# A change to a kernel

A Trainium2 kernel in Tile for eight cores. Each change is traced through the code before it is run; then its result is given, and at the end why.

## The inputs

From the reference program:

~~~python
D_MODEL = 1024
BATCH = 1
SEQ = 256
DEPTH = 1
MIX_WIDTH = D_MODEL
MOBA_HEAD_DIM = 64
MOBA_WIDTH = MIX_WIDTH // 2
MOBA_HEADS = MOBA_WIDTH // MOBA_HEAD_DIM
MOBA_BLOCK = 256
MOBA_TOPK = 3
MOBA_Q_CHUNK = 64
GDN_HEAD_DIM = 128
GDN_WIDTH = MIX_WIDTH - MOBA_WIDTH
GDN_HEADS = GDN_WIDTH // GDN_HEAD_DIM
GDN_CONV = 4
GDN_CHUNK = 64
N_GROUPS = 4
EXPERTS_PER_GROUP = 8
EXPERT_TOPK = 2
EXPERT_FF = D_MODEL // 4
RMS_EPS = 1e-6
IN_SPLITS = (MOBA_WIDTH, MOBA_WIDTH, MOBA_WIDTH, 3 * GDN_WIDTH, GDN_WIDTH, GDN_HEADS, GDN_HEADS)
IN_PROJ_WIDTH = 3 * MOBA_WIDTH + 4 * GDN_WIDTH + 2 * GDN_HEADS
kernel_name = 'hybrid_moba_gdn_hmoe'
_drawn_inputs = setup_float32
def setup_float32(seed: int = 0) -> dict:
    key = jax.random.key(0)
    ks = jax.random.split(key, 16)
    f32 = jnp.float32
    D = D_MODEL
    x = jax.random.normal(ks[0], (BATCH, SEQ, D), f32)
    attn_norm = 1.0 + 0.02 * jax.random.normal(ks[1], (DEPTH, D), f32)
    w_in = jax.random.normal(ks[2], (DEPTH, D, IN_PROJ_WIDTH), f32) * D ** -0.5
    conv_w = jax.random.normal(ks[3], (DEPTH, GDN_CONV, 3 * GDN_WIDTH), f32) * GDN_CONV ** -0.5
    A_log = jnp.log(jax.random.uniform(ks[4], (DEPTH, GDN_HEADS), f32, 1.0, 16.0))
    dt = jnp.exp(jax.random.uniform(ks[5], (DEPTH, GDN_HEADS), f32, np.log(1e-3), np.log(1e-1)))
    dt_bias = dt + jnp.log(-jnp.expm1(-dt))
    gdn_norm = 1.0 + 0.02 * jax.random.normal(ks[6], (DEPTH, GDN_HEAD_DIM), f32)
    w_out = jax.random.normal(ks[7], (DEPTH, MIX_WIDTH, D), f32) * MIX_WIDTH ** -0.5
    ffn_norm = 1.0 + 0.02 * jax.random.normal(ks[8], (DEPTH, D), f32)
    w_group = jax.random.normal(ks[9], (DEPTH, D, N_GROUPS), f32) * D ** -0.5
    w_router = jax.random.normal(ks[10], (DEPTH, D, N_GROUPS * EXPERTS_PER_GROUP), f32) * D ** -0.5
    w_gate = jax.random.normal(ks[11], (DEPTH, N_GROUPS, EXPERTS_PER_GROUP, D, EXPERT_FF), f32) * D ** -0.5
    w_up = jax.random.normal(ks[12], (DEPTH, N_GROUPS, EXPERTS_PER_GROUP, D, EXPERT_FF), f32) * D ** -0.5
    w_down = jax.random.normal(ks[13], (DEPTH, N_GROUPS, EXPERTS_PER_GROUP, EXPERT_FF, D), f32) * EXPERT_FF ** -0.5
    final_norm = 1.0 + 0.02 * jax.random.normal(ks[14], (D,), f32)
    return {'x': x, 'attn_norm': attn_norm, 'w_in': w_in, 'conv_w': conv_w, 'A_log': A_log,
            'dt_bias': dt_bias, 'gdn_norm': gdn_norm, 'w_out': w_out, 'ffn_norm': ffn_norm,
            'w_group': w_group, 'w_router': w_router, 'w_gate': w_gate, 'w_up': w_up,
            'w_down': w_down, 'final_norm': final_norm}
def setup_float32(seed=0):
    import zlib
    import numpy as np
    out = dict(_drawn_inputs(seed))
    spreads = {}
    factors = {'gdn_norm': 3.486, 'final_norm': 8.219, 'ffn_norm': 3.303}
    for name, (base, spread) in spreads.items():
        noise = np.random.default_rng([zlib.crc32(name.encode()), seed]).standard_normal(out[name].shape)
        drawn = base * np.exp(spread * noise) if base else spread * noise
        out[name] = __import__('jax').numpy.asarray(drawn.astype(out[name].dtype))
    for name, factor in factors.items():
        out[name] = (out[name] * factor).astype(out[name].dtype)
    return out
def setup_inputs():
    return {k: jnp.asarray(v).astype(jnp.bfloat16) for k, v in setup_float32(0).items()}
~~~

## The kernel

This version passes the check below. Parts that the changes do not touch are left out, as marked.

~~~python
import contextlib
import ml_dtypes
import numpy as np
import concourse.bass as bass
from concourse import mybir
F32 = mybir.dt.float32
BF = mybir.dt.bfloat16
FH = mybir.dt.float16
OP = mybir.AluOpType
AF = mybir.ActivationFunctionType
AX = mybir.AxisListType
ET = mybir.EngineType
GROUP = [list(range(8))]
NEG = -1.0e30
CAP = 32
EPS = 1e-6
OFF = 512.0
def input_shard_spec():
    return {
        "w_gate": (None, ("core_a", "core_b"), "hbm", None, None),
        "w_up": (None, ("core_a", "core_b"), "hbm", None, None),
        "w_down": (None, ("core_a", "core_b"), "hbm", None, None),
    }
def _const_tables():
    r = np.arange(128)
    p, f = r[:, None], r[None, :]
    cols = {}
    cols["m8"] = ((p // 8 == f // 8) & (p < f)).astype(np.float32)
# ... lines 29 to 32 left out
    cols["upper_s"] = (p < f) + OFF * (p == f)
    cols["iota"] = np.broadcast_to(np.arange(CAP, dtype=np.float32)[None, :], (128, CAP))
    cols["tok4"] = (p % 32 == f % 32).astype(np.float32)
    for tt in range(2):
        cols[f"sel{tt}"] = (p % 16 + 16 * tt == r[None, :32]).astype(np.float32)
    off, at, parts = {}, 0, []
    for k, v in cols.items():
# ... lines 40 to 43 left out
def kernel(tc, ins, outs):
# ... lines 45 to 48 left out
    ctab = nc.inline_tensor(carr)
    def mm(o, l, r, start=True, stop=True, tp=None):
        t.matmul(o, lhsT=l, rhs=r, start=start, stop=stop, tile_position=tp)
    with tc.sbuf_pool(name="sb", bufs=1) as sb, contextlib.ExitStack() as es:
        def T(name, shape, dt=F32):
            return sb.tile(shape, dt, name=name)
        id_ = T("id_", [128, 128], BF)
        id16 = T("id16", [128, 128], FH)
        g16 = T("g16", [128, 128], FH)
        ident = id_[:]
        x_nat = T("x_nat", [128, 2, 1024], BF)
        ct = T("ct", list(carr.shape), BF)
        vec = T("vec", [16, 128], BF)
        w_k = T("w_k", [128, 8, 128], BF)
        w_q = T("w_q", [128, 8, 128], BF)
        w_v = T("w_v", [128, 8, 128], BF)
        w_n = T("w_n", [128, 8, 128], BF)
        w_ab = T("w_ab", [128, 8, 2, 4], BF)
        w_a2 = T("w_a2", [128, 8, 2, 1], BF)
        w_m = T("w_m", [128, 8, 128], BF)
        adr = T("adr", [128, 2, 4], BF)
        gnr = T("gnr", [128, 64], BF)
        wr = T("wr", [128, 8, 36], BF)
        w_row = T("w_row", [128, 1024], BF)
        w_o = T("w_o", [128, 8, 128], BF)
        x_sl = T("x_sl", [128, 2, 128], BF)
        wgu = T("wgu", [128, 4, 8, 512], BF)
        wd = T("wd", [128, 4, 2, 1024], BF)
        fin = T("fin", [128, 256], BF)
        xv = ins["x"][0].rearrange("(t p) d -> t p d", p=128)
        w_in = ins["w_in"][0].rearrange("(k p) c -> p k c", p=128)
        wov = ins["w_out"][0].rearrange("(a r p) c -> a p r c", a=2, p=64)
        fnv = ins["final_norm"].rearrange("(q c) -> q c", q=4)
        def wload(eng, dst, off, n):
            eng.dma_start(out=dst, in_=w_in[:, :, bass.ds(off, n)])
        cvs = T("cvs", [4, 1536], BF)
        ones = T("ones", [128, 128], BF)
        ones32 = T("ones32", [128, 128])
        nhalf = T("nhalf", [128, 2])
        phalf = T("phalf", [128, 2])
        idz = T("idz", [128, 256])
        id32 = idz[:, 0:128]
        raws = {nm: T("raw_" + nm, [128, 260], FH) for nm in ("gk", "gq", "gv")}
        with tc.manual_schedule(engines={ET.SP, ET.Activation, ET.Pool, ET.DVE}):
            v.memset(ones[:], 1.0)
            v.memset(ones32[:], 1.0)
            v.memset(nhalf[:], -0.5)
            v.memset(phalf[:], 0.5)
            for nm in raws:
                v.memset(raws[nm][:, 0:4], 0.0)
            v.memset(idz[:, 128:256], 0.0)
            nc.scalar.dma_start(out=x_nat[:, 0], in_=xv[0])
            wload(nc.scalar, w_ab[:].rearrange("p k a b -> p k (a b)"), 3584, 8)
            nc.scalar.dma_start(out=x_nat[:, 1], in_=xv[1])
            nc.scalar.dma_start(out=vec[0:8], in_=ins["attn_norm"][0].rearrange("(k p) -> k p", p=128))
            nc.gpsimd.affine_select(out=id_[:], in_=ones[:], pattern=[[1, 128]], compare_op=OP.is_equal, fill=0.0, base=0, channel_multiplier=-1)
            nc.gpsimd.dma_start(out=cvs[:], in_=ins["conv_w"][0])
            nc.gpsimd.dma_start(out=adr[:, 0], in_=ins["A_log"][0:1, :].partition_broadcast(128))
            nc.gpsimd.dma_start(out=adr[:, 1], in_=ins["dt_bias"][0:1, :].partition_broadcast(128))
            g.tensor_copy(id32, ident)
            g.tensor_copy(id16[:], ident)
            g.tensor_scalar(g16[:], ident, -1.0, 0.0, OP.mult, OP.add)
            pid_v = nc.vector.partition_id()
            half = pid_v % 2
            pidj = T("pidj", [128, 1])
            v.tensor_copy(pidj[:], ones32[:, bass.ds(half * 64, 1)])
            pid_g = nc.gpsimd.partition_id()
            pid = nc.sync.partition_id()
            h128 = (pid // 2) * 128
            head = pid_g // 2
            wload(nc.sync, w_k[:], 2048 + h128, 128)
            wload(nc.sync, w_q[:], 1536 + h128, 128)
            wload(nc.sync, w_v[:], 2560 + h128, 128)
            wload(nc.sync, w_n[:, :, 64:128], 3072 + pid * 64, 64)
            wload(nc.sync, w_n[:, :, 0:64], 1024 + pid * 64, 64)
            nc.sync.dma_start(out=ct[:], in_=ctab[:, :])
            nc.sync.dma_start(out=gnr[:], in_=ins["gdn_norm"][0:1, bass.ds((pid % 2) * 64, 64)].partition_broadcast(128))
            nc.sync.dma_start(out=vec[8:16], in_=ins["ffn_norm"][0].rearrange("(k p) -> k p", p=128))
            wload(nc.sync, w_m[:, :, 0:64], pid * 64, 64)
            wload(nc.sync, w_m[:, :, 64:128], 512 + pid * 64, 64)
            nc.sync.dma_start(out=wr[:, :, 0:4], in_=ins["w_group"][0].rearrange("(k p) c -> p k c", p=128))
            nc.sync.dma_start(out=wr[:, :, 4:36], in_=ins["w_router"][0].rearrange("(k p) c -> p k c", p=128))
            nc.sync.dma_start(out=w_row[0:64], in_=ins["w_out"][0][bass.ds(pid * 64, 64), :])
            nc.sync.dma_start(out=w_row[64:128], in_=ins["w_out"][0][bass.ds(512 + pid * 64, 64), :])
            nc.sync.dma_start(out=x_sl[:], in_=ins["x"][0].rearrange("(t p) d -> p t d", p=128)[:, :, bass.ds(pid * 128, 128)])
            for a in range(2):
                nc.sync.dma_start(out=w_o[64 * a : 64 * a + 64], in_=wov[a][:, :, bass.ds(pid * 128, 128)])
            for e in range(4):
                nc.sync.dma_start(out=wgu[:, e, :, 0:256], in_=ins["w_gate"][0, 0, e].rearrange("(k p) f -> p k f", p=128))
                nc.sync.dma_start(out=wgu[:, e, :, 256:512], in_=ins["w_up"][0, 0, e].rearrange("(k p) f -> p k f", p=128))
            for e in range(3):
                nc.sync.dma_start(out=wd[:, e], in_=ins["w_down"][0, 0, e].rearrange("(k p) d -> p k d", p=128))
        def C(name, a=0, n=None):
            o, w = coff[name]
            return ct[:, o + a : o + (n if n is not None else w)]
        def pow_(o, i, e=nhalf):
            g.tensor_tensor(o, i, e[:, 0 : i.shape[1]], OP.pow)
        psA = tc.psum_pool(name="ps", bufs=1)
        es.enter_context(tc.manual_schedule(engines={ET.PE, ET.Activation, ET.DVE, ET.Pool}))
        with psA as ps:
            def P(name, shape=None, dt=F32, tag="b"):
                return ps.tile(shape or [128, 512], dt, name=name, tag=tag, bufs=5 if tag == "b" else 1)
            def warmup(n, name):
                p = P(name, tag="kk")
                for _ in range(n):
                    mm(p[:, 0:128], ones[:], ones[:])
            warm = T("warm", [128, 1])
            s.activation(warm[:], ones32[:, 0:1], AF.Tanh)
            warmup(22, "wu0")
            cv = T("cv", [4, 3, 128], BF)
            g.tensor_copy(cv[:], cvs[:].rearrange("p (i c) -> p i c", i=3)[:, :, bass.ds(head * 128, 128)])
            ssx = T("ssx", [128, 3])
            junk = T("junk", [128, 2, 1024], BF)
            v.scalar_tensor_tensor(junk[:, 0], x_nat[:, 0], 1.0 / 1024, x_nat[:, 0], OP.mult, OP.mult, accum_out=ssx[:, 0:1])
            s.activation(junk[:, 1, 0:512], x_nat[:, 1, 0:512], AF.Square, scale=1.0 / 32, accum_out=ssx[:, 1:2])
            v.scalar_tensor_tensor(junk[:, 1, 512:1024], x_nat[:, 1, 512:1024], 1.0 / 1024, x_nat[:, 1, 512:1024], OP.mult, OP.mult, accum_out=ssx[:, 2:3])
            xh = T("xh", [128, 8, 256], FH)
            pvec = P("pvec", [128, 64], BF, tag="h0")
            xTp = [P(f"xTp{i}", [128, 2, 256], BF) for i in range(4)]
            anf = T("anf", [128, 8])
            vf = T("vf", [128, 12])
            KO = (2, 0, 3, 1, 6, 4, 7, 5)
            for tt in range(2):
                for i in range(8):
                    k = KO[i] if tt else i
                    t.transpose(xTp[k // 2][:, k % 2, tt * 128 : tt * 128 + 128], x_nat[:, tt, k * 128 : k * 128 + 128], ident)
                    if tt == 1 and i == 0:
                        t.transpose(pvec[:, 0:8], vec[0:8], id_[0:8, 0:8])
                        for c in range(3):
                            t.transpose(pvec[:, 8 + 4 * c : 12 + 4 * c], cv[:, c], id_[0:4, 0:4])
                        s.activation(anf[:], pvec[:, 0:8], AF.Copy)
            rx = T("rx", [128, 2])
            g.tensor_tensor(ssx[:, 1:2], ssx[:, 1:2], ssx[:, 2:3], OP.add)
            g.tensor_scalar(ssx[:, 0:2], ssx[:, 0:2], EPS, 0.0, OP.add, OP.add)
            pow_(rx[:], ssx[:, 0:2])
            g.tensor_copy(w_a2[:], w_ab[:, :, :, bass.ds(head, 1)])
            rx8 = T("rx8", [128, 2])
            adf = T("adf", [128, 2, 1])
            dr = T("dr", [128, 2, 128])
            def mkh(k):
                if (k // 2) % 2:
                    v.tensor_scalar(xh[:, k], xTp[k // 2][:, k % 2], anf[:, k : k + 1], None, OP.mult)
                else:
                    s.activation(xh[:, k], xTp[k // 2][:, k % 2], AF.Copy, scale=anf[:, k : k + 1])
            for k in KO:
                mkh(k)
            DG = T("DG", [128, 12, 128], BF)
            s.activation(vf[:], pvec[:, 8:20], AF.Copy)
            for tt in range(2):
                v.tensor_scalar(dr[:, tt], id32, rx[:, tt : tt + 1], None, OP.mult)
            def mkdg(e, i):
                if e is v:
                    for j in range(4 * i, 4 * i + 4):
                        v.tensor_scalar(DG[:, j], ident, vf[:, j : j + 1], None, OP.mult)
                else:
                    e.tensor_tensor(DG[:, 4 * i : 4 * i + 4], ident.unsqueeze(1).to_broadcast([128, 4, 128]), vf[:, 4 * i : 4 * i + 4].unsqueeze(2).to_broadcast([128, 4, 128]), OP.mult)
            mkdg(v, 1)
            mkdg(g, 0)
            def projT(p, w, ks_=range(8)):
                for i in ks_:
                    k = KO[i]
                    mm(p[:, 0:256], w[:, k], xh[:, k], start=i == 0, stop=i == 7)
            RB = T("RB", [128, 256])
            pab = [P(f"pab{i}", tag=f"h{i}") for i in range(2)]
            pgk = P("pgk")
            g.tensor_copy(adf[:], adr[:, :, bass.ds(head, 1)])
            pdu = P("pdu", tag="kk")
            rbp = P("rbp", tag="kk")
            def dum(n):
                for _ in range(n):
                    mm(pdu[:, 0:256], ident, x_nat[:, 0, 0:256])
            HS = [slice(0, 128), slice(128, 256)]
            dum(2)
            for k in range(8):
                projT(pgk, w_k, [k])
                if k < 3:
                    dum(1)
                for tt in range(2):
                    mm(pab[tt][:, 0:2], xh[:, KO[k], HS[tt]], w_a2[:, KO[k], :, 0], start=k == 0, stop=k == 7)
            for tt in range(2):
                mm(rbp[:, HS[tt]], ones32[:], dr[:, tt])
            eA = T("eA", [128, 1])
            s.activation(eA[:], adf[:, 0], AF.Exp)
            for tt in range(2):
                s.activation(RB[:, HS[tt]], rbp[:, HS[tt]], AF.Copy)
            fnt = T("fnt", [128, 16])
            fnf = fnt[:, 8:16]
            i8 = T("i8", [128, 128], BF)
            tk32 = T("tk32", [128, 128])
            mA = T("mA", [128, 2])
            g.tensor_scalar(mA[:], eA[:].to_broadcast([128, 2]), -1.0, 0.0, OP.mult, OP.add)
            nk = T("nk", [128, 2])
            fk = T("fk", [128, 2])
            def rawv(nm, p, c=slice(0, 256)):
                v.tensor_tensor(raws[nm][:, 4 + c.start : 4 + c.stop], p[:, c], RB[:, c], OP.mult)
            def conv(nm, i, p, c=slice(0, 256)):
                for j in range(4):
                    mm(p[:, 0 : c.stop - c.start], DG[:, 4 * i + j], raws[nm][:, 1 + j + c.start : 1 + j + c.stop], start=j == 0, stop=j == 3)
            aa = T("aa", [128, 2, 2])
            er = T("er", [128, 2, 2])
            for tt in range(2):
                v.tensor_scalar(aa[:, tt], pab[tt][:, 0:2], rx[:, tt : tt + 1], None, OP.mult)
            v.tensor_scalar(er[:, 1], aa[:, :, 0], adf[:, 1], 0.0, OP.add, OP.max)
            v.scalar_tensor_tensor(er[:, 0], er[:, 1], -2.0, aa[:, :, 0], OP.mult, OP.add)
            pgq = P("pgq")
            projT(pgq, w_q, range(3))
            pck = [P(f"pck{i}") for i in range(2)]
            thk = T("thk", [128, 256])
            ks = T("a_gk", [128, 256])
            for tt in range(2):
                rawv("gk", pgk, HS[tt])
            for tt in range(2):
                conv("gk", 1, pck[tt], HS[tt])
            projT(pgq, w_q, range(3, 8))
            pgv = P("pgv")
            projT(pgv, w_v)
            tb = T("tb", [128, 2])
            gm = T("gm", [128, 2, 2])
            s.activation(gm[:, 0], er[:, 0], AF.Exp, bias=adf[:, 1])
            for tt in range(2):
                s.activation(thk[:, HS[tt]], pck[tt][:, 0:128], AF.Tanh, scale=0.5)
                v.scalar_tensor_tensor(ks[:, HS[tt]], thk[:, HS[tt]], 1.0, pck[tt][:, 0:128], OP.add, OP.mult)
            s.activation(gm[:, 1], er[:, 1], AF.Exp, scale=mA[:, 0:1])
            s.activation(tb[:], aa[:, :, 1], AF.Tanh, scale=0.5)
            dec = T("dec", [128, 2])
            g.tensor_scalar(dec[:], gm[:, 0], 1.0, 0.0, OP.add, OP.add)
            g.tensor_tensor(dec[:], dec[:], mA[:], OP.pow)
            dd = T("dd", [128, 2, 128])
            rawv("gq", pgq)
            for tt in range(2):
                v.tensor_scalar(dd[:, tt], id32, dec[:, tt : tt + 1], gm[:, 1, tt : tt + 1], OP.mult, OP.mult)
            rawv("gv", pgv)
            bsel = T("bsel", [128, 2])
            g.tensor_scalar(bsel[:], tb[:], 1.0, 0.5, OP.add, OP.mult)
            mkdg(g, 2)
            kk = P("kk", tag="kk")
            kd = [kk[:, 0:128], kk[:, 128:256]]
            rg = P("rg")
            rg0 = P("rg0", tag="h0")
            zv = T("zv", [128, 2, 128])
            st = {"mv": zv}
            for tt in range(2):
                mm(kd[tt], ks[:, HS[tt]], ks[:, HS[tt]])
            mm(rg0[:, HS[0]], ones32[:], dd[:, 0])
            mm(rg[:, HS[1]], ones32[:], dd[:, 1])
            pcq = P("pcq")
            conv("gq", 0, pcq)
            pnat = P("pnat")
            def pn(tt, ks_=range(8)):
                for k in ks_:
                    mm(pnat[:, HS[tt]], xh[:, k, HS[tt]], w_n[:, k, 0:128], start=k == 0, stop=k == 7)
            early = {
                "Pa": lambda: pn(0, range(4)),
                "Pb": lambda: pn(0, range(4, 8)),
                "Pe": lambda: pn(1, range(4)),
                "Pf": lambda: pn(1, range(4, 8)),
                "Mz": lambda: projT(st["m"], w_m, range(4)),
                "e01": lambda: v.tensor_tensor_scan(E[:, 128:256], rg[:, 128:256], idz[:, 128:256], E[:, 127:128], OP.mult, OP.add),
                "M0": lambda: projT(st["m"], w_m, range(4, 6)),
                "M1": lambda: projT(st["m"], w_m, range(6, 8)),
            }
            SCHED = ["Pa Pb Pe Pf", "e01 Mz M0 M1", "c", "ff", "es q2 n128", "n32", "cv", "wc0 q3", "v2 m", "m2", "sk nd1", "s0 s1 s2", "zv0", "nd0 s3", "s4 k01 nd", "k0 vt", "k1 nn", "zv1 z1", "z2 k2", "k3 k4", "k5", "w0", "w1 pt", "w2", "pv w3", "", "wc2 xs", "", ""]
            for n in SCHED[0].split():
                early[n]()
            st["m"] = P("pm")
            E = T("E", [128, 384])
            Nh = [T(f"Nh{i}", [128, 128], FH) for i in range(2)]
            v.tensor_tensor_scan(E[:, 0:128], rg0[:, 0:128], id32, 0.0, OP.mult, OP.add)
            jd = T("jd", [128, 2, 128])
            for tt in range(2):
                v.scalar_tensor_tensor(jd[:, tt], kd[tt], 4 * EPS, id32, OP.add, OP.mult, accum_out=nk[:, tt : tt + 1])
            v.reciprocal(fk[:], nk[:])
            v.tensor_tensor_scan(E[:, 256:384], rg[:, 128:256], id32, 0.0, OP.mult, OP.add)
            v.tensor_tensor(fk[:], bsel[:], fk[:], OP.mult)
            v.scalar_tensor_tensor(Nh[0][:], kd[0], fk[:, 0:1], E[:, 0:128], OP.mult, OP.mult)
            v.scalar_tensor_tensor(Nh[1][:], kd[1], fk[:, 1:2], E[:, 256:384], OP.mult, OP.mult)
            i16 = id16[:]
            N8, N8T, IN8T, N32T, N128T = [None] * 2, [None] * 2, [None] * 2, [None] * 2, [None] * 2
            ntp = P("ntp", [128, 256], FH)
            for i in range(2):
                t.transpose(ntp[:, HS[i]], Nh[i][:], i16)
                tl = T(f"ns{i}", [128, 5, 128], FH)
                N8[i], N8T[i], IN8T[i], N32T[i], N128T[i] = (tl[:, j] for j in range(5))
                v.tensor_tensor(N8[i], Nh[i][:], C("m8"), OP.mult)
            for i in range(2):
                v.tensor_tensor(N8T[i], ntp[:, HS[i]], C("m8T"), OP.mult)
            for i in range(2):
                v.tensor_tensor(IN8T[i], i16, N8T[i], OP.subtract)
# ... lines 337 to 339 left out
            N = T("N", [128, 128])
# ... lines 341 to 346 left out
            PQ = T("PQ", [128, 384])
# ... lines 348 to 354 left out
            def f_q2():
                th = T("th_gq", [128, 256])
                s.activation(th[:], pcq[:, 0:256], AF.Tanh, scale=0.5)
                v.scalar_tensor_tensor(qs[:], th[:], 1.0, pcq[:, 0:256], OP.add, OP.mult)
            def f_q3():
                qsq = T("qsq", [128, 256])
                s.activation(qsq[:], qs[:], AF.Square)
                st["qsq"] = qsq
            def f_cv():
                st["cv"] = P("pcv")
                conv("gv", 2, st["cv"])
            def f_v2():
                th = T("th_gv", [128, 256])
                s.activation(th[:], st["cv"][:, 0:256], AF.Tanh, scale=0.5)
                v.scalar_tensor_tensor(vs[:], th[:], 1.0, st["cv"][:, 0:256], OP.add, OP.mult)
            def f_zv(tt):
                return lambda: s.activation(zv[:, tt], pnat[:, HS[tt]], AF.Copy, scale=rx[:, tt : tt + 1])
            def f_es():
                g.tensor_tensor(Es[:, 0], E[:, 0:128], id32, OP.subtract)
                g.tensor_tensor(Es[:, 1], E[:, 256:384], id32, OP.subtract)
            def f_z1():
                zt = T("zt", [128, 2, 64])
                s.activation(zt[:], zv[:, :, 64:128], AF.Tanh, scale=0.5)
                gnf = T("gnf", [128, 64])
                g.tensor_scalar(gnf[:], gnr[:], 0.5, 0.0, OP.mult, OP.add)
                g.tensor_tensor(zg[:], zv[:, :, 64:128], gnf[:].unsqueeze(1).to_broadcast([128, 2, 64]), OP.mult)
                st["zt"] = zt
            def f_z2():
                v.scalar_tensor_tensor(zg[:], st["zt"][:], 1.0, zg[:], OP.add, OP.mult)
            def f_m():
                s.activation(qT[:], st["m"][0:64, 0:256], AF.Copy)
            def f_m2():
                v.tensor_tensor(kT[:], st["m"][64:128, 0:256], RB[64:128], OP.mult)
            def f_qk(b):
                def f():
                    if b == 0:
                        st["qk"] = P("qk")
                    p = st["qk"]
                    if b < 3:
                        mm(p[:, b * 128 : b * 128 + 128], ks[:, (b // 2) * 128 : (b // 2) * 128 + 128], qs[:, ((b + 1) // 2) * 128 : ((b + 1) // 2) * 128 + 128])
                    else:
                        for tt in range(2):
                            mm(p[:, 384 + tt : 385 + tt], st["qsq"][:, tt * 128 : tt * 128 + 128], ones32[:, 0:1])
                return f
            def f_qk2():
                p = st["qk"]
                v.tensor_scalar(eq[:], p[:, 384:386], 128 * EPS / 4, 128 * EPS * EPS, OP.mult, OP.add)
                v.scalar_tensor_tensor(PQ[:, 0:256], p[:, 0:256], fk[:, 0:1], E[:, 0:256], OP.mult, OP.mult)
            def f_qk3():
                v.scalar_tensor_tensor(PQ[:, 256:384], st["qk"][:, 256:384], fk[:, 1:2], E[:, 256:384], OP.mult, OP.mult)
            def f_vt():
                p = P("vtp")
                for tt in range(2):
                    t.transpose(p[:, tt * 128 : tt * 128 + 128], vs[:, tt * 128 : tt * 128 + 128], id32)
                for tt in range(2):
                    s.activation(vn[:, tt], p[:, tt * 128 : tt * 128 + 128], AF.Copy, scale=sk[:, tt : tt + 1])
            def f_sc(b):
                def f():
                    if b == 0:
                        st["sc"] = P("sc")
                    sc = st["sc"]
                    q, k = (b + 1) // 2, b // 2
                    o = sc[:, b * 128 : b * 128 + 128]
                    mm(o, qT[:, q * 128 : q * 128 + 128], kT[:, k * 128 : k * 128 + 128], stop=b == 1)
                    if b != 1:
                        mm(o, ident, C("causal"), start=False)
                return f
            def f_sc2():
                sc = st["sc"]
                mx = T("mx", [128, 2])
                v.tensor_reduce(mx[:, 0:1], sc[:, 0:128], AX.X, OP.max)
                v.tensor_reduce(mx[:, 1:2], sc[:, 128:384], AX.X, OP.max)
                nmx = T("nmx", [128, 2])
                v.scalar_tensor_tensor(nmx[:], mx[:], -0.125, rx[:], OP.mult, OP.mult)
                st["nmx"] = nmx
            def f_sc3():
                sc = st["sc"]
                nmx = st["nmx"]
                pe_ = T("pe_", [128, 384])
                rs = T("rs", [128, 2])
                s.activation(pe_[:, 0:128], sc[:, 0:128], AF.Exp, bias=nmx[:, 0:1], scale=rx8[:, 0:1], accum_out=rs[:, 0:1])
                s.activation(pe_[:, 128:384], sc[:, 128:384], AF.Exp, bias=nmx[:, 1:2], scale=rx8[:, 1:2], accum_out=rs[:, 1:2])
                rr = T("rr", [128, 2])
                st["pe"], st["rr"], st["rs"] = pe_, rr, rs
            def f_pt():
                ptp = P("ptp")
                for b in range(3):
                    t.transpose(ptp[:, b * 128 : b * 128 + 128], st["pe"][:, b * 128 : b * 128 + 128], id32)
                pT = T("pT", [128, 384])
                s.activation(pT[:], ptp[:, 0:384], AF.Copy)
                st["pT"] = pT
                v.reciprocal(st["rr"][:], st["rs"][:])
            def f_pv():
                pT, mv, rr = st["pT"], st["mv"], st["rr"]
                p = P("pam")
                mm(p[:, 0:64], pT[:, 0:128], mv[:, 0, 0:64])
                mm(p[:, 64:128], pT[:, 128:256], mv[:, 0, 0:64], stop=False)
                mm(p[:, 64:128], pT[:, 256:384], mv[:, 1, 0:64], start=False)
                for tt in range(2):
                    v.tensor_scalar(nat[:, tt, 0:64], p[:, tt * 64 : tt * 64 + 64], rr[:, tt : tt + 1], None, OP.mult)
            wrw = T("wrw", [128, 8, 72], BF)
            wrh, wrl = wrw[:, :, 0:36], wrw[:, :, 36:72]
# ... lines 457 to 459 left out
            def f_wc0():
                wrf = T("wrf", [128, 8, 36])
                g.tensor_tensor(wrf[:], wr[:], fnf.unsqueeze(2).to_broadcast([128, 8, 36]), OP.mult)
                g.tensor_copy(wrh, wrf[:])
                g.tensor_tensor(wrl, wrf[:], wrh, OP.subtract)
                g.tensor_copy(wsl[:].rearrange("p a b -> p (a b)").unsqueeze(1), wrw[:, bass.ds(pid_g, 1)])
            wrT = T("wrT", [128, 8, 128], BF)
            def f_wc1(a):
                def f():
                    p = P(f"wrp{a}", [128, 2, 128], BF)
                    for k in range(2):
                        t.transpose(p[:, k], w_row[:, (2 * a + k) * 128 : (2 * a + k) * 128 + 128], ident)
                    s.activation(wrT[:, 2 * a : 2 * a + 2], p[:], AF.Copy)
                return f
            def f_xs():
                p2 = P("xsp", [128, 1024], BF)
                for tt in range(2):
                    t.transpose(p2[:, tt * 128 : tt * 128 + 128], x_sl[:, tt], ident)
                s.activation(xsT[:], p2[:, 0:256], AF.Copy)
            def f_wc2():
                p = P("wcp")
                for k in range(8):
                    mm(p[:, 0:72], wrT[:, k], wrw[:, k], start=k == 0, stop=k == 7)
                v.tensor_reduce(Wc[:], p[:, 0:72].rearrange("p (a b) -> p b a", a=2), AX.X, OP.add)
            def f_nd():
                v.scalar_tensor_tensor(N[:], kk[:, 256:384], fk[:, 0:1], E[:, 128:256], OP.mult, OP.mult)
            def f_nn():
                p = P("nnp")
                t.transpose(p[:, 0:128], N[:], id32)
                s.activation(Nn[:], p[:, 0:128], AF.Copy)
            def f_nd2(i):
                def f():
                    v.scalar_tensor_tensor(Nd[:, i], kd[i], fk[:, i : i + 1], Es[:, i], OP.mult, OP.mult)
                    g.tensor_copy(Ns[i][:], Nd[:, i])
                    g.tensor_tensor(Nl[i][:], Nd[:, i], Ns[i][:], OP.subtract)
                return f
            def f_c():
                g.tensor_scalar(rx8[:], rx[:], 0.125, 0.0, OP.mult, OP.add)
                g.tensor_scalar(i8[:], ident, 0.125, 0.0, OP.mult, OP.add)
                g.tensor_copy(tk32[:], C("tok4"))
            def f_sk():
                g.tensor_scalar(sk[:], nk[:], 1.0 / 16, 0.0, OP.mult, OP.add)
                pow_(sk[:], sk[:], phalf)
            def f_ff():
                p = P("pvec3", [128, 64], BF)
                t.transpose(p[:, 0:16], vec[:], id_[0:16, 0:16])
                s.activation(fnt[:], p[:, 0:16], AF.Copy)
            def f_n32():
                for i in range(2):
                    v.tensor_tensor(N32T[i], ntp[:, HS[i]], C("m32T"), OP.mult)
            def f_n128():
                for i in range(2):
                    v.tensor_tensor(N128T[i], ntp[:, HS[i]], C("m128T"), OP.mult)
            def f_k01():
                mm(kk[:, 256:384], ks[:, HS[0]], ks[:, HS[1]])
            items = {
                "cv": f_cv, "v2": f_v2, "vt": f_vt, "sk": f_sk, "q2": f_q2, "q3": f_q3, "es": f_es, "n32": f_n32, "n128": f_n128,
# ... lines 517 to 522 left out
            def filler():
                if fill:
                    for f in fill.pop(0):
                        f()
            def evac(name, p, i, neg=False):
                a = T(f"{name}_{i}", [128, 256], FH)
                if i == 0:
                    if neg:
                        v.tensor_scalar(a[:], p[:, 0:256], -1.0, None, OP.mult)
                    else:
                        v.tensor_copy(a[:], p[:, 0:256])
                else:
                    s.activation(a[:], p[:, 0:256], AF.Copy, scale=-1.0 if neg else 1.0)
                return a[:, 0:128], a[:, 128:256]
            S, Pt, X = [0, 0], [0, 0], [0, 0]
# ... lines 538 to 557 left out
            for lv, NT in (("a", N32T), ("b", N128T)):
                M, Q = [0, 0], [0, 0]
# ... lines 560 to 579 left out
            R, Z = [0, 0], [0, 0]
            def rmm(i):
                p = P(f"pr{i}", tag=f"h{i}")
                mm(p[:, 0:128], g16[:], i16, stop=False)
                mm(p[:, 0:128], i16, X[i][1], start=False, stop=False)
                mm(p[:, 0:128], Ns[i][:], X[i][1], start=False, stop=False)
                mm(p[:, 0:128], Nl[i][:], X[i][1], start=False)
                R[i] = T(f"R{i}", [128, 128], FH)
                if i == 0:
                    v.tensor_scalar(R[i][:], p[:, 0:128], -1.0, None, OP.mult)
                else:
                    s.activation(R[i][:], p[:, 0:128], AF.Copy, scale=-1.0)
            def zmm(i):
                p = P(f"pz{i}", tag=f"h{i}")
                mm(p[:, 0:128], i16, X[i][0], stop=False)
                mm(p[:, 0:128], R[i][:], X[i][0], start=False)
                Z[i] = T(f"Z{i}", [128, 128])
                if i == 0:
                    v.tensor_copy(Z[i][:], p[:, 0:128])
                else:
                    s.activation(Z[i][:], p[:, 0:128], AF.Copy)
            rmm(0)
            filler()
# ... lines 603 to 614 left out
            TT = T("TT", [128, 128])
            s.activation(TT[:], ptt[:, 0:128], AF.Copy, scale=-1.0)
            pu1 = P("pu1", tag="kk")
            mm(pu1[:, 0:128], Z[1][:], vn[:, 1], stop=False)
            filler()
# ... lines 620 to 629 left out
            for tt in range(2):
                c = slice(tt, tt + 1)
                s.activation(jo[:, tt], po[tt][:, 0:128], AF.Square, scale=128.0**-0.5, accum_out=so[:, c])
                v.tensor_tensor(so[:, c], so[:, c], eq[:, c], OP.add)
                pow_(ro[:, c], so[:, c])
# ... lines 635 to 644 left out
            for tt in range(2):
                o = pl[:, tt * 64 : tt * 64 + 36]
                t.transpose(pmx[tt][:, 0:128], nat[:, tt], id32)
                v.tensor_copy(mixf[:, HS[tt]], pmx[tt][:, 0:128])
                s.activation(mix[tt][:], pmx[tt][:, 0:128], AF.Copy)
            for tt in range(2):
                o = pl[:, tt * 64 : tt * 64 + 36]
                mm(o, xsT[:, HS[tt]], wsl[:, 0], stop=False)
                mm(o, xsT[:, HS[tt]], wsl[:, 1], start=False, stop=False)
                mm(o, mixf[:, HS[tt]], Wc[:], start=False)
            v.tensor_copy(part[:].rearrange("p (a b) -> p a b", a=2), pl[:, 0:128].rearrange("p (a b) -> p a b", a=2)[:, :, 0:36])
            mixa = [T(f"mixa{i}", [128, 8, 128], BF) for i in range(2)]
# ... lines 657 to 664 left out
            def dummy(n, name):
                p = P(name, tag="kk")
                for _ in range(n):
                    mm(p[:, 0:256], ident, xh[:, 0])
            ncap = T("ncap", [128, 1])
            v.memset(ncap[:], -float(CAP))
            iota = T("iota", [128, CAP])
            v.tensor_scalar(iota[:], C("iota"), OFF, None, OP.add)
            dummy(6, "dm0")
            ppad = P("ppad", tag="kk")
            PAD = 16
            for _ in range(PAD):
                mm(ppad[:, 0:8], ident, ident[:, 0:8])
            x2n = [T(f"x2n{i}", [128, 128], BF) for i in range(2)]
            ssp = T("ssp", [128, 2])
            jk2 = T("jk2", [128, 2, 128])
            for tt in range(2):
                px = P(f"px{tt}", tag=f"h{tt}")
                mm(px[:, 0:128], ident, x_sl[:, tt], stop=False)
                for k in range(8):
                    mm(px[:, 0:128], mixa[tt][:, k], w_o[:, k], start=False, stop=k == 7)
                if tt == 0:
                    v.tensor_copy(x2n[tt][:], px[:, 0:128])
                else:
                    s.activation(x2n[tt][:], px[:, 0:128], AF.Copy)
                s.activation(jk2[:, tt], px[:, 0:128], AF.Square, scale=1.0 / 32, accum_out=ssp[:, tt : tt + 1])
            s.activation(wd[0:1, 3, 0, 0:1], x2n[1][0:1, 0:1], AF.Copy)
            nc.sync.dma_start(out=wd[:, 3], in_=ins["w_down"][0, 0, 3].rearrange("(k p) d -> p k d", p=128))
            nc.sync.dma_start(out=fin[:], in_=bass.AP(fnv.tensor, fnv.offset, [[256, 4], [0, 32], [1, 256]]))
# ... lines 694 to 702 left out
        with tc.psum_pool(name="pm", bufs=8) as pm:
            def PM(name, shape=None, dt=F32):
                return pm.tile(shape or [128, 512], dt, name=name, tag="m")
            pdm = PM("dm1")
            for _ in range(8):
                mm(pdm[:, 0:256], ident, xh[:, 0])
            yp = [[None] * 2, [None] * 2]
            def resid(tt):
                for hf in range(2):
                    yp[tt][hf] = PM(f"yp{tt}{hf}")
                    mm(yp[tt][hf][:].rearrange("p (r c) -> p r c", r=4), i8[:], x2a[tt][:, hf * 4 : hf * 4 + 4], stop=False)
            resid(0)
            L = T("L", [128, 2, 36])
# ... lines 716 to 748 left out
            G = T("G", [128, 2, 4, CAP], BF)
            iob = iota[:].unsqueeze(1).to_broadcast([128, 8, CAP])
            def onehot(src):
                v.tensor_tensor(G[:].rearrange("p a e c -> p (a e) c"), iob, src.unsqueeze(2).to_broadcast([128, 8, CAP]), OP.is_equal)
# ... lines 753 to 755 left out
            pos = T("pos", [128, 8])
            s.activation(pcs[:], pq[:, 0:4], AF.Relu, bias=ncap[:], accum_out=ovf[:])
            s.activation(pos[:], pp[:, 0:8], AF.Copy)
            oall = nc.alloc_registers("over")
            oregs = {r.engine: r for r in oall}
            def load_over(eng):
                nc.reg_load(oregs[eng], ovf[0:1, 0:1].bitcast(mybir.dt.int32))
# ... lines 763 to 772 left out
            def TS(name, *args):
                if name not in shared:
                    shared[name] = T(name, *args)
                return shared[name]
            def experts(tag, first):
# ... lines 778 to 787 left out
                for q in range(4):
                    if q % 2:
                        for k in (2 * q, 2 * q + 1):
                            s.activation(xg[:, k], pg[q][:, (k % 2) * 128 : (k % 2) * 128 + 128], AF.Copy, scale=fnf[:, k : k + 1])
                    else:
                        v.tensor_tensor(xg[:, 2 * q : 2 * q + 2], pg[q][:, 0:256].rearrange("p (a c) -> p a c", a=2), fnf[:, 2 * q : 2 * q + 2].unsqueeze(2).to_broadcast([128, 2, 128]), OP.mult)
# ... lines 794 to 804 left out
                if first:
                    v.tensor_tensor(sh[:], sh[:], r2[:].unsqueeze(2).to_broadcast([128, 2, 37]), OP.mult)
                    s.activation(ex[:], sh[:], AF.Exp)
                    load_over(ET.DVE)
                    load_over(ET.Activation)
# ... lines 810 to 820 left out
                W = TS("W", [128, 2, 4, CAP], BF)
                WT = TS("WT", [128, 2, 128], BF)
                pt = PM("pT" + tag, [128, 1024], BF)
                for m in range(2):
                    s.activation(th[:, HS[m]], ph[m][:, 0:128], AF.Tanh, scale=rsl[:])
                def chain(m):
                    v.scalar_tensor_tensor(th[:, HS[m]], th[:, HS[m]], 1.0, ph[m][:, 0:128], OP.add, OP.mult)
                    v.tensor_tensor(hid[:, HS[m]], th[:, HS[m]], ph[m][:, 128:256], OP.mult)
                pd = []
                def down(m, hf):
                    if m == 0:
                        pd.append(PM(f"pd{tag}{hf}"))
                    for e in range(4):
                        mm(pd[hf][32 * e : 32 * e + 32, :], hT[:, m, 32 * e : 32 * e + 32], wd[:, e, m, hf * 512 : hf * 512 + 512], start=m == 0, stop=m == 1, tp=(0, 32 * e))
                chain(0)
                t.transpose(pt[:, HS[0]], hid[:, HS[0]], ident)
                s.activation(hT[:, 0], pt[:, HS[0]], AF.Copy)
                chain(1)
                if first:
                    resid(1)
                down(0, 0)
                t.transpose(pt[:, HS[1]], hid[:, HS[1]], ident)
                s.activation(hT[:, 1], pt[:, HS[1]], AF.Copy)
                if first:
                    v.tensor_tensor(wle[:], ex[:, :, bass.ds(pid_v * 4 + 4, 4)], den[:].unsqueeze(2).to_broadcast([128, 2, 4]), OP.mult)
# ... lines 846 to 849 left out
                for tt in range(2):
                    t.transpose(pw[:, HS[tt]], W[:, tt].rearrange("p e c -> p (e c)"), ident)
                down(1, 0)
                down(1, 1)
# ... lines 854 to 915 left out
~~~

## The check

Each version is built for the chip and then run in the instruction-level simulator with its race detector on. The run must end, and the outputs must be finite and agree with the reference within bounds. A version can fail by a data race, a semaphore race, a deadlock, NaN or inf, wrong values, a read of memory that it has not written, or a refusal by the build. The simulator fills memory that was never written with NaN and refuses most reads of bytes that still belong to an earlier tile. Tile gives a tile its slot at its first write; tiles of one tag take their slots in the order in which the code first writes them, while other ready work may be reordered; a deadlock over slots is found when the kernel is built. The race detector takes semaphore waits and drains, with what follows from them, as order. Queue order serves between TensorE's matmuls and transposes, except in the row-tile case below; on another engine it does not order a compute instruction's write after an earlier compute instruction's read, whatever the distance. It also counts as data races, when nothing orders them, two engines on one PSUM bank and 32-partition quadrant, reads included; two matmuls from different row tiles of one tiling mode into one bank and quadrant; and two Pool instructions in which different Q7 cores both read or both write the same 16 partitions, the cores being counted from each operand's start partition. A wait on an engine's compute instruction covers its earlier compute instructions. Most reads of SBUF or PSUM bytes last written under another tensor's name are refused, padding included.

## Change 1, to the kernel above

~~~diff
--- before.py
+++ after.py
@@ -98,9 +98,9 @@
                 v.memset(raws[nm][:, 0:4], 0.0)
             v.memset(idz[:, 128:256], 0.0)
             nc.scalar.dma_start(out=x_nat[:, 0], in_=xv[0])
-            wload(nc.scalar, w_ab[:].rearrange("p k a b -> p k (a b)"), 3584, 8)
             nc.scalar.dma_start(out=x_nat[:, 1], in_=xv[1])
             nc.scalar.dma_start(out=vec[0:8], in_=ins["attn_norm"][0].rearrange("(k p) -> k p", p=128))
+            wload(nc.scalar, w_ab[:].rearrange("p k a b -> p k (a b)"), 3584, 8)
             nc.gpsimd.affine_select(out=id_[:], in_=ones[:], pattern=[[1, 128]], compare_op=OP.is_equal, fill=0.0, base=0, channel_multiplier=-1)
             nc.gpsimd.dma_start(out=cvs[:], in_=ins["conv_w"][0])
             nc.gpsimd.dma_start(out=adr[:, 0], in_=ins["A_log"][0:1, :].partition_broadcast(128))
@@ -160,8 +160,7 @@
             ssx = T("ssx", [128, 3])
             junk = T("junk", [128, 2, 1024], BF)
             v.scalar_tensor_tensor(junk[:, 0], x_nat[:, 0], 1.0 / 1024, x_nat[:, 0], OP.mult, OP.mult, accum_out=ssx[:, 0:1])
-            s.activation(junk[:, 1, 0:512], x_nat[:, 1, 0:512], AF.Square, scale=1.0 / 32, accum_out=ssx[:, 1:2])
-            v.scalar_tensor_tensor(junk[:, 1, 512:1024], x_nat[:, 1, 512:1024], 1.0 / 1024, x_nat[:, 1, 512:1024], OP.mult, OP.mult, accum_out=ssx[:, 2:3])
+            s.activation(junk[:, 1], x_nat[:, 1], AF.Square, scale=1.0 / 32, accum_out=ssx[:, 1:2])
             xh = T("xh", [128, 8, 256], FH)
             pvec = P("pvec", [128, 64], BF, tag="h0")
             xTp = [P(f"xTp{i}", [128, 2, 256], BF) for i in range(4)]
@@ -174,11 +173,11 @@
                     t.transpose(xTp[k // 2][:, k % 2, tt * 128 : tt * 128 + 128], x_nat[:, tt, k * 128 : k * 128 + 128], ident)
                     if tt == 1 and i == 0:
                         t.transpose(pvec[:, 0:8], vec[0:8], id_[0:8, 0:8])
+                        v.tensor_copy(anf[:], pvec[:, 0:8])
+                    if tt == 1 and i == 3:
                         for c in range(3):
                             t.transpose(pvec[:, 8 + 4 * c : 12 + 4 * c], cv[:, c], id_[0:4, 0:4])
-                        s.activation(anf[:], pvec[:, 0:8], AF.Copy)
             rx = T("rx", [128, 2])
-            g.tensor_tensor(ssx[:, 1:2], ssx[:, 1:2], ssx[:, 2:3], OP.add)
             g.tensor_scalar(ssx[:, 0:2], ssx[:, 0:2], EPS, 0.0, OP.add, OP.add)
             pow_(rx[:], ssx[:, 0:2])
             g.tensor_copy(w_a2[:], w_ab[:, :, :, bass.ds(head, 1)])
@@ -186,24 +185,24 @@
             adf = T("adf", [128, 2, 1])
             dr = T("dr", [128, 2, 128])
             def mkh(k):
-                if (k // 2) % 2:
+                if (k // 2) % 2 or k == 5:
                     v.tensor_scalar(xh[:, k], xTp[k // 2][:, k % 2], anf[:, k : k + 1], None, OP.mult)
                 else:
                     s.activation(xh[:, k], xTp[k // 2][:, k % 2], AF.Copy, scale=anf[:, k : k + 1])
-            for k in KO:
-                mkh(k)
+            for i in range(8):
+                mkh(KO[i])
+                if i == 2:
+                    v.tensor_copy(vf[:], pvec[:, 8:20])
             DG = T("DG", [128, 12, 128], BF)
-            s.activation(vf[:], pvec[:, 8:20], AF.Copy)
             for tt in range(2):
                 v.tensor_scalar(dr[:, tt], id32, rx[:, tt : tt + 1], None, OP.mult)
             def mkdg(e, i):
-                if e is v:
+                if e is s:
                     for j in range(4 * i, 4 * i + 4):
-                        v.tensor_scalar(DG[:, j], ident, vf[:, j : j + 1], None, OP.mult)
+                        s.activation(DG[:, j], ident, AF.Copy, scale=vf[:, j : j + 1])
                 else:
                     e.tensor_tensor(DG[:, 4 * i : 4 * i + 4], ident.unsqueeze(1).to_broadcast([128, 4, 128]), vf[:, 4 * i : 4 * i + 4].unsqueeze(2).to_broadcast([128, 4, 128]), OP.mult)
-            mkdg(v, 1)
-            mkdg(g, 0)
+            mkdg(s, 1)
             def projT(p, w, ks_=range(8)):
                 for i in ks_:
                     k = KO[i]
@@ -218,25 +217,27 @@
                 for _ in range(n):
                     mm(pdu[:, 0:256], ident, x_nat[:, 0, 0:256])
             HS = [slice(0, 128), slice(128, 256)]
+            def abp(k):
+                for tt in range(2):
+                    mm(pab[tt][:, 0:2], xh[:, KO[k], HS[tt]], w_a2[:, KO[k], :, 0], start=k == 0, stop=k == 7)
             dum(2)
             for k in range(8):
                 projT(pgk, w_k, [k])
                 if k < 3:
                     dum(1)
-                for tt in range(2):
-                    mm(pab[tt][:, 0:2], xh[:, KO[k], HS[tt]], w_a2[:, KO[k], :, 0], start=k == 0, stop=k == 7)
             for tt in range(2):
                 mm(rbp[:, HS[tt]], ones32[:], dr[:, tt])
+            for k in range(8):
+                abp(k)
             eA = T("eA", [128, 1])
             s.activation(eA[:], adf[:, 0], AF.Exp)
-            for tt in range(2):
-                s.activation(RB[:, HS[tt]], rbp[:, HS[tt]], AF.Copy)
             fnt = T("fnt", [128, 16])
             fnf = fnt[:, 8:16]
             i8 = T("i8", [128, 128], BF)
             tk32 = T("tk32", [128, 128])
             mA = T("mA", [128, 2])
             g.tensor_scalar(mA[:], eA[:].to_broadcast([128, 2]), -1.0, 0.0, OP.mult, OP.add)
+            mkdg(g, 0)
             nk = T("nk", [128, 2])
             fk = T("fk", [128, 2])
             def rawv(nm, p, c=slice(0, 256)):
@@ -244,30 +245,36 @@
             def conv(nm, i, p, c=slice(0, 256)):
                 for j in range(4):
                     mm(p[:, 0 : c.stop - c.start], DG[:, 4 * i + j], raws[nm][:, 1 + j + c.start : 1 + j + c.stop], start=j == 0, stop=j == 3)
+            for tt in range(2):
+                v.tensor_tensor(raws["gk"][:, 4 + tt * 128 : 132 + tt * 128], pgk[:, HS[tt]], rbp[:, HS[tt]], OP.mult)
             aa = T("aa", [128, 2, 2])
             er = T("er", [128, 2, 2])
-            for tt in range(2):
+            tb = T("tb", [128, 2])
+            gm = T("gm", [128, 2, 2])
+            for tt in range(2):
+                s.activation(er[:, 0, tt : tt + 1], pab[tt][:, 0:1], AF.Abs, scale=rx[:, tt : tt + 1], bias=adf[:, 1])
                 v.tensor_scalar(aa[:, tt], pab[tt][:, 0:2], rx[:, tt : tt + 1], None, OP.mult)
+            s.activation(gm[:, 0], er[:, 0], AF.Exp, scale=-1.0)
             v.tensor_scalar(er[:, 1], aa[:, :, 0], adf[:, 1], 0.0, OP.add, OP.max)
-            v.scalar_tensor_tensor(er[:, 0], er[:, 1], -2.0, aa[:, :, 0], OP.mult, OP.add)
+            for tt in range(2):
+                s.activation(RB[:, HS[tt]], rbp[:, HS[tt]], AF.Copy)
             pgq = P("pgq")
             projT(pgq, w_q, range(3))
             pck = [P(f"pck{i}") for i in range(2)]
             thk = T("thk", [128, 256])
             ks = T("a_gk", [128, 256])
             for tt in range(2):
-                rawv("gk", pgk, HS[tt])
-            for tt in range(2):
                 conv("gk", 1, pck[tt], HS[tt])
+            for tt in range(2):
+                s.activation(thk[:, HS[tt]], pck[tt][:, 0:128], AF.Tanh, scale=0.5)
+                v.scalar_tensor_tensor(ks[:, HS[tt]], thk[:, HS[tt]], 1.0, pck[tt][:, 0:128], OP.add, OP.mult)
             projT(pgq, w_q, range(3, 8))
+            kk = P("kk", tag="kk")
+            kd = [kk[:, 0:128], kk[:, 128:256]]
+            for tt in range(2):
+                mm(kd[tt], ks[:, HS[tt]], ks[:, HS[tt]])
             pgv = P("pgv")
             projT(pgv, w_v)
-            tb = T("tb", [128, 2])
-            gm = T("gm", [128, 2, 2])
-            s.activation(gm[:, 0], er[:, 0], AF.Exp, bias=adf[:, 1])
-            for tt in range(2):
-                s.activation(thk[:, HS[tt]], pck[tt][:, 0:128], AF.Tanh, scale=0.5)
-                v.scalar_tensor_tensor(ks[:, HS[tt]], thk[:, HS[tt]], 1.0, pck[tt][:, 0:128], OP.add, OP.mult)
             s.activation(gm[:, 1], er[:, 1], AF.Exp, scale=mA[:, 0:1])
             s.activation(tb[:], aa[:, :, 1], AF.Tanh, scale=0.5)
             dec = T("dec", [128, 2])
@@ -281,18 +288,14 @@
             bsel = T("bsel", [128, 2])
             g.tensor_scalar(bsel[:], tb[:], 1.0, 0.5, OP.add, OP.mult)
             mkdg(g, 2)
-            kk = P("kk", tag="kk")
-            kd = [kk[:, 0:128], kk[:, 128:256]]
             rg = P("rg")
             rg0 = P("rg0", tag="h0")
             zv = T("zv", [128, 2, 128])
             st = {"mv": zv}
-            for tt in range(2):
-                mm(kd[tt], ks[:, HS[tt]], ks[:, HS[tt]])
+            pcq = P("pcq")
+            conv("gq", 0, pcq)
             mm(rg0[:, HS[0]], ones32[:], dd[:, 0])
             mm(rg[:, HS[1]], ones32[:], dd[:, 1])
-            pcq = P("pcq")
-            conv("gq", 0, pcq)
             pnat = P("pnat")
             def pn(tt, ks_=range(8)):
                 for k in ks_:
~~~

### Trace

1. The diff, in order.
 - The `w_ab` DMA moves behind `x_nat[:, 1]` and `vec[0:8]` on the ScalarE queue.
 - One `Square` over all 1024 columns replaces the ScalarE/VectorE split. `ssx[:, 2:3]` and its Pool add go.
 - `anf` is copied by VectorE, and the three `cv` transposes move from i == 0 to i == 3 (`pvec`, tag h0).
 - `mkh` gives k = 5 to VectorE. `vf` is copied by VectorE after the third `mkh`.
 - `mkdg` gets a ScalarE form, used for DG[4:8]. `mkdg(g, 0)` moves behind `mA`.
 - The `pab` matmuls become `abp(k)`, after `rbp`.
 - The gk product reads `pgk` and `rbp` directly. The `RB` copies come later.
 - `er[:, 0]` comes from ScalarE `AF.Abs`. `tb` and `gm` are made earlier.
 - `kk` is written before `pgv`, and `pcq` before `rg0` and `rg`.

2. Is `w_ab` landed when read? Its reader is `g.tensor_copy(w_a2[:], w_ab[:, :, :, bass.ds(head, 1)])`, on the same tile name. The tile dependency makes Pool wait for the DMA's completion, so the place on the queue only affects time. No issue.

3. Does the sum of squares keep its value? (x/32)² is x²/1024, accumulated over 1024 columns into `ssx[:, 1:2]`. The Pool step reads only `ssx[:, 0:2]`, and both columns are written by accumulators. Column 2 now has no writer and no reader. `junk[:, 1]` has shape [128, 1024], as does its input. Same value.

4. `pvec`: at tt = 1, i = 0 the PE writes columns 0:8 and VectorE copies them to `anf`. At i = 3 the PE writes 8:12, 12:16 and 16:20 of the same bank. Could that write meet the VectorE read? Both are accesses to one tile, and Tile orders a same-bank pair of engines, so the transposes follow the copy. The copy needs nothing later than the i = 0 transpose, so there is no cycle. `vf` then reads 8:20, all twelve columns written. Closed.

5. `xTp[2]` holds k = 4, read by ScalarE, and k = 5, now read by VectorE. The Trainium skill's PSUM page counts two readers on one bank and quadrant as a collision. Both reads are on one tile, so Tile's bank tracking orders them. All eight `xh` planes are written: 2, 3, 5, 6, 7 by VectorE and 0, 1, 4 by ScalarE.

6. DG: `s.activation(DG[:, j], ident, AF.Copy, scale=vf[:, j : j + 1])` for j = 4 to 7 gives the same diagonals, with a [128,1] fp32 scale. `conv("gk", 1, …)` reads 4 to 7. `conv("gq", 0, …)` reads 0 to 3, from `mkdg(g, 0)`, now behind `mA`. Pool reaches it after `eA`, which needs only `adf`, copied earlier on Pool. No wait runs backwards.

7. Tags kk and h0. In kk the order is wu0, pdu, rbp, kk. The readers of `rbp` are the two gk products and the two `RB` copies, all placed before the ScalarE tanh and VectorE product that make `ks`, and the `kk` matmul needs `ks`. In h0 the order is pvec, pab0, rg0. `pab[0]` is read by Abs and by `aa`, which do not depend on `rg0`. No cycle in either.

8. Tag b, five slots. First writes run xTp0..3, pgk, pgq, pck0, pck1, pgv, pcq, rg, pnat, pm, ntp. Does swapping pcq and rg strand a slot? pcq can take the bank of `pgk`, released by the gk product. rg, pnat, pm and ntp can take those of pck0, pck1, `pgq` and pgv; `pgq` is released by `rawv("gq", pgq)`, which conv gq already waited for.

9. `pvec3` (item "ff") then needs a slot while `pcq` is still held by the later "q2". Were slots dealt strictly in turn, it would get pcq's and block ScalarE against itself. Slots come from a free pool, however, and "e01" in an earlier slot of SCHED has already released rg. That suspicion closes on the printed order. The left-out solver stages may hold further tag-b tiles, but none can precede ntp.

10. The softplus: before, er0 = a − 2·max(a + b, 0), with bias b in Exp, i.e. −|a + b|. Now `AF.Abs` of pab·rx + b, then Exp with scale −1: the same quantity. `er[:, 1]` still holds max(a + b, 0), and `gm[:, 1]` still uses it. Abs and `aa` read one `pab` bank from two engines and are ordered as in step 5.

11. The gk product: `v.tensor_tensor(raws["gk"][:, 4 + tt * 128 : 132 + tt * 128], pgk[:, HS[tt]], rbp[:, HS[tt]], OP.mult)`. The output columns are 4:132 and 132:260, inside 260, so the shapes are sound. But where do the inputs live? `pgk = P("pgk")` is PSUM tag b, and `rbp = P("rbp", tag="kk")` is PSUM too. The removed line was `rawv("gk", pgk, HS[tt])`, whose second operand was `RB`, an SBUF tile. In the new form both tensor inputs are PSUM.

12. The Trainium skill's PSUM page says a VectorE instruction may take at most one tensor input from PSUM, and that a second is read as zeros with no error. The exemption for pointer scalars does not apply, since `rbp[:, HS[tt]]` is a full [128,128] tensor. Does another line make it legal? The `RB` copies come later and feed only `rawv("gq")`, `rawv("gv")` and `f_m2`. Nothing copies rbp before the gk product. The operand pair stands, in both trips, tt = 0 and tt = 1.

13. What follows if the build lets it through? By the chip's behaviour raws["gk"] gets zeros, so pck = 0 and ks = 0. nk becomes 4·EPS from the diagonal, so its reciprocal is finite: the delta-rule branch would be finite and wrong. If the simulator reads both operands plainly, the values come out right. The skill does not say whether the builder checks this rule.

14. Remaining places: moving `kk` ahead of pgv needs only ks, and `f_k01` and `f_nd` use columns 256:384 later, as before. `conv("gq")` before `rg0` reads raws gq and DG 0 to 3, both made. Nothing there fails.

15. Weighing: ordering, slots and values elsewhere hold. The one definite break is the two-PSUM-input VectorE multiply, an operand pair the hardware rules forbid on every schedule. It is met first at the build, so a refusal is the most likely outcome. Wrong values rank next if it is not checked, and a pass remains possible if neither build nor simulator enforces the rule.

Verdict before the run: the build refuses it (chance of passing: 22 in 100).

### Result

The version was refused by the build.

~~~text
AssertionError: tensor_tensor: in0 and in1 cannot both be in PSUM; an instruction reads at most one non-scalar input from PSUM (copy one to SBUF first)
~~~

## Trying a fix

Steps 11 and 12 found it: the message's in0 is `pgk[:, HS[tt]]` and in1 `rbp[:, HS[tt]]`, both PSUM. One operand must reach SBUF first; moving the `RB` copies up supplies that without an extra copy, since later readers need `RB` too.

~~~diff
--- before.py
+++ after.py
@@ -247,5 +247,6 @@
                     mm(p[:, 0 : c.stop - c.start], DG[:, 4 * i + j], raws[nm][:, 1 + j + c.start : 1 + j + c.stop], start=j == 0, stop=j == 3)
             for tt in range(2):
-                v.tensor_tensor(raws["gk"][:, 4 + tt * 128 : 132 + tt * 128], pgk[:, HS[tt]], rbp[:, HS[tt]], OP.mult)
+                s.activation(RB[:, HS[tt]], rbp[:, HS[tt]], AF.Copy)
+                rawv("gk", pgk, HS[tt])
             aa = T("aa", [128, 2, 2])
             er = T("er", [128, 2, 2])
@@ -257,6 +258,4 @@
             s.activation(gm[:, 0], er[:, 0], AF.Exp, scale=-1.0)
             v.tensor_scalar(er[:, 1], aa[:, :, 0], adf[:, 1], 0.0, OP.add, OP.max)
-            for tt in range(2):
-                s.activation(RB[:, HS[tt]], rbp[:, HS[tt]], AF.Copy)
             pgq = P("pgq")
             projT(pgq, w_q, range(3))
~~~

Each gk product now reads PSUM `pgk` and SBUF `RB`, and each half of `RB` is written just before its use. The ScalarE copies wait only for `rbp`, so `kk` still finds its slot freed. The refusal came before `AF.Abs` was reached, so that function, the swapped `pcq` and `rg`, and left-out tag-b tiles remain the risks. The printed slot lifetimes show no cycle, so a pass is likely. Chance of passing: 84 in 100.

The patched version passed the check.

The pass confirms that the operand pair was the fault and that `AF.Abs` and the swapped `pcq` and `rg` hold in the check; the patched version was not run on a chip. The patch cures the fault. It gives up the direct read of `rbp`: each gk product again waits for its ScalarE copy into `RB`. The other moves of the change stay.

## Why change 1 failed

The deciding rule is that a VectorE instruction may take at most one tensor input from PSUM, pointer scalars not counted; the Trainium skill's PSUM page states it, and the build enforces it. Before the change, `rawv("gk", pgk, HS[tt])` kept it: its second input was the SBUF tile `RB`, which ScalarE had filled from `rbp` beforehand.

On a chip. The build refuses this version, so no program exists and nothing reaches a chip.

The trace in hindsight. The forecast was right. Step 11 found the operand pair by asking where each input lives, and step 12 brought the rule and looked for an earlier copy of `rbp`, finding none. One detail of step 8 is false: it lists the first write of `pm` before that of `ntp`. `pm` is first written by the item "Mz", which stands in the second entry of `SCHED`, and no line from `st["m"] = P("pm")` to the `ntp` transposes runs it, so `ntp` is written first; the verdict did not turn on this. Step 9 leans partly on left-out solver stages. Step 13 left open whether the builder checks the rule; the message settles that it does, so the pass kept in step 15 was not available. The refused run did not test the slot, bank and value checks in steps 2 to 10 and 14. The patched version passed with those lines kept, except that the `RB` copies again precede the gk products and are now the only readers of `rbp`.

To carry over. When a change drops an SBUF staging copy and feeds a VectorE two-tensor instruction directly, look up the pool of both inputs: at most one non-scalar input may lie in PSUM.
